# A change to a kernel

A Trainium2 kernel in raw Bass. Each change is traced through the code before it is run; then its result is given, and at the end why.

## The inputs

From the reference program:

~~~python
D_MODEL = 1024
BATCH = 1
SEQ = 1024
DEPTH = 1
MIX_WIDTH = D_MODEL
PLE_DIM = 256
DA_WIDTH = MIX_WIDTH // 2
DA_HEADS = 4
DA_V_DIM = DA_WIDTH // DA_HEADS
DA_HEAD_DIM = DA_V_DIM // 2
ROT_DIM = DA_HEAD_DIM // 4
ROPE_THETA = 500000.0
Q_BLOCK = 128
HG_WIDTH = MIX_WIDTH - DA_WIDTH
HG_HEADS = 4
HG_KEY_DIM = HG_WIDTH // HG_HEADS
HG_VAL_DIM = HG_WIDTH // HG_HEADS
CHUNK = 64
D_FF = 2816
CONV_WIDTH = 3
EPS = 1e-6
IN_SPLIT_SIZES = (
    DA_HEADS * 2 * DA_HEAD_DIM,
    DA_HEADS * 2 * DA_HEAD_DIM,
    DA_HEADS * DA_V_DIM,
    HG_HEADS * HG_KEY_DIM,
    HG_HEADS * HG_KEY_DIM,
    HG_HEADS * HG_KEY_DIM,
    HG_HEADS * HG_VAL_DIM,
    HG_HEADS * HG_VAL_DIM,
)
IN_COLS = sum(IN_SPLIT_SIZES)
IN_SPLIT_POINTS = tuple(int(c) for c in np.cumsum(IN_SPLIT_SIZES)[:-1])
HEAD_DIM = 64
CONV_HEADS = 4
ATTN_HEADS = 8
SGU_HEADS = 4
CONV_W = CONV_HEADS * HEAD_DIM
ATTN_W = ATTN_HEADS * HEAD_DIM
SGU_W = SGU_HEADS * HEAD_DIM
D_MIX = CONV_W + ATTN_W + SGU_W
def setup_inputs(seed=0):
    out = dict(first_inputs(seed))
    for name, value in second_inputs(seed + 1).items():
        if name != "x":
            out[name + "_2"] = value
    return out
def setup_inputs(seed=0):
    import zlib
    import numpy as np
    out = dict(_drawn_inputs(seed))
    spreads = {}
    factors = {'lam_q1': 64.0,
     'hg_lb_gamma': 3.104,
     'ffn_conv_b': 5.149,
     'norm_ple_g': 6.537,
     'q_norm_g_2': 5.144,
     'k_norm_g_2': 7.132,
     'sgu_norm_g_2': 6.376,
     'sgu_b_2': 4.696,
     'norm3_g_2': 36.358}
    for name, (base, spread) in spreads.items():
        noise = np.random.default_rng([zlib.crc32(name.encode()), seed]).standard_normal(out[name].shape)
        drawn = base * np.exp(spread * noise) if base else spread * noise
        out[name] = jnp.asarray(drawn.astype(out[name].dtype))
    for name, factor in factors.items():
        out[name] = (out[name] * factor).astype(out[name].dtype)
    return out
~~~

## The kernel

This version passes the check below. Parts that the changes do not touch are left out, as marked.

~~~python
import itertools
from contextlib import ExitStack
import numpy as np
import concourse.bass as bass
from concourse import mybir
F32 = mybir.dt.float32
F32R = mybir.dt.float32r
I32 = mybir.dt.int32
ALU = mybir.AluOpType
ACT = mybir.ActivationFunctionType
AX_X = mybir.AxisListType.X
P = 128
T = 1024
HALF = 512
KT = 8
# ... lines 16 to 75 left out
B_OF = ("T4", "T1", "T3", "B11", "T2", "B21", "B22")
# ... lines 77 to 112 left out
        self.before = [max([m for m in range(n) if self.slot[m] == self.slot[n]], default=None)
                       for n in range(self.entries)]
# ... lines 115 to 190 left out
SEGS = [seg for j in range(KT) for seg in
# ... lines 192 to 200 left out
def da_slots(h):
# ... lines 202 to 204 left out
    return [[steps.pop(0) for _ in range(n)] for n in (1, 1, 0) + (1, 2, 1) * (KT - 1) + (1, 1, 0)]
# ... lines 206 to 212 left out
def hg_slots(h):
    steps = filling(*hg_fill(h), 1)[0]
    counts = (5, 6, 3, 3, 2, 3, 2, 4, 2, 1, 2, 1, 2, 3, 2, 2, 2, 3)
    slots = [[steps.pop(0) for _ in range(n)] for n in counts]
    return slots
def out_fill():
    steps = filling(U_OUT, KT, 1, HEADS, 0, 51)[0]
    counts = (2, 5, 4, 3, 3, 3, 3, 3, 3, 3, 3, 3, 2, 3, 2, 2, 2, 2)
    return [[steps.pop(0) for _ in range(n)] for n in counts]
# ... lines 222 to 227 left out
def sb_slots(p):
# ... lines 229 to 233 left out
    return [[steps.pop(0) for _ in range(m)] for m in counts]
S_SUM = 13
def bass_two_blocks(nc, io):
    ctx = ExitStack()
    with ctx:
        def at(name, cols, off, dt=F32, parts=P):
            shape = [parts, *cols] if isinstance(cols, tuple) else [parts, cols]
            return nc.alloc_sbuf_tensor_at(name, shape, dt, offset=SBUF_BASE + off)
        def sem(name):
            return ctx.enter_context(nc.semaphore(name))
        KB = 1024
# ... lines 245 to 257 left out
        c_buf = at("c_buf", T, TMP + 8256)
        ss = at("ss", T, TMP + 8256 + 4096)
        CST = TMP + 8256 + 8192
        ident = at("ident", P, CST)
        cst = at("cst", 104, CST + 512)
        vec = at("vec", NVEC, CST + 928)
        VEC_END = CST + 928 + (4 * NVEC + 31) // 32 * 32
        der = at("der", NDER, VEC_END)
        SM_END = VEC_END + (4 * NDER + 31) // 32 * 32
        rows = at("rows", (2, 16), SM_END)
        dsum = at("dsum", (2, 2, KT), SM_END + 128)
        rsm = at("rsm", P, SM_END + 256)
        guard = at("guard", P, SM_END + 256 + 512)
        one = cst[:, 0:1]
        invf = cst[:, 4:5]
        lower_rows, upper_rows = cst[:, 72:104], cst[:, 56:88]
        heads = (cst[:, 24:56], cst[:, 8:40])
        S0 = 64 * KB
        spread = at("spread", T, -15 * KB)
        spread_g = at("spread_g", T, (64 + 48) * KB)
        xpart = [at(f"part{k}", T, (16 + 4 * k if k < 4 else 32 + 4 * k) * KB) for k in range(KT)]
        ma_hi = [at(f"ma_hi{k}", T, o * KB, F32R) for k, o in enumerate((-15, -11, -7, 64))]
        ma_lo = [at(f"ma_lo{k}", T, (128 + 4 * k) * KB, F32R) for k in range(HEADS)]
        mg_hi = [at(f"mg_hi{k}", T, S0 + o * KB, F32R) for k, o in enumerate((8, 12, 36, 52))]
        mg_lo = [at(f"mg_lo{k}", T, S0 + o * KB, F32R) for k, o in enumerate((4, 32, 48, 24))]
        dq = [at("dq_even", (2, T), S0), at("dq_odd", (2, T), 144 * KB)]
        dqs = [[at(f"dqs{m}_even", T, (152 + 4 * m) * KB, F32R) for m in range(2)],
# ... lines 285 to 292 stand in the diff
        de1 = at("de1", T, S0 + 24 * KB)
        dwt = at("dwt", (2, HALF), S0 + 32 * KB)
        cosm = at("cosm", T, S0 + 40 * KB)
        sinm = at("sinm", T, S0 + 44 * KB)
        ang = at("ang", T, S0 + 49 * KB)
        ang2 = at("ang2", 64, S0 + 53 * KB)
        ang0 = at("ang0", 64, S0 + 53 * KB + 256)
        angt = at("angt", 64, S0 + 53 * KB + 512)
        third_hi = at("third_hi", T, S0 + 24 * KB, F32R)
        third_lo = at("third_lo", T, S0 + 32 * KB, F32R)
        other_q = dvt[:, :, :].rearrange("p c e -> p (c e)")
        posi = at("posi", 64, S0 + 57 * KB, mybir.dt.int32)
        turn_ = [at("turn_sin", 64, S0 + 58 * KB), at("turn_cos", 64, S0 + 58 * KB + 256),
                 at("turn_neg", 64, S0 + 58 * KB + 512)]
        hq = [at("hq_even", T, S0), at("hq_odd", T, TMP)]
        hz = [[at("hzf_even", T, S0 + 4 * KB), at("hzb_even", T, S0 + 8 * KB)],
              [at("hzf_odd", T, TMP + 4 * KB), at("hzb_odd", T, TMP + 8256 + 4096)]]
        hv = at("hv", T, S0 + 12 * KB)
        hg = at("hg", T, S0 + 16 * KB)
        hvt = at("hvt", (KT, P), S0 + 20 * KB)
        hk = at("hk", (2, T), S0 + 24 * KB)
        hf_ = at("hf", (2, T), S0 + 32 * KB)
        hqd = at("hqd", (2, T), S0 + 40 * KB)
        hdec = at("hdec", 2 * (T - 8), S0 + 48 * KB)
        hatt = at("hatt", T, S0 + 56 * KB)
        hkd = at("hkd", (KT, P), S0 + 60 * KB)
# ... lines 319 to 410 left out
        pieces = (slice(0, HALF), slice(HALF, HALF + HALF // 2), slice(HALF + HALF // 2, T))
        def ring(tile, r):
            return tile[:, r // 2, r % 2 * HALF:(r % 2 + 1) * HALF]
        ps = ctx.enter_context(nc.psum_tensor("ps", [P, 8, HALF], F32))
# ... lines 415 to 431 left out
        x_out = sem("x_out")
        out_done = sem("out_done")
        h_hi = sem("h_hi")
        h_lo = sem("h_lo")
        sq_ready = sem("sq_ready")
        ss_ready = sem("ss_ready")
        ss_zero = sem("ss_zero")
        st_sum = sem("st_sum")
        st_var = sem("st_var")
        st_root = sem("st_root")
        st_inv = sem("st_inv")
        st_bc = sem("st_bc")
        fac_out = sem("fac_out")
        fac_in = sem("fac_in")
        qk_fac_out = sem("qk_fac_out")
        qk_fac_in = sem("qk_fac_in")
        guarded = sem("guarded")
        rstd_ready = sem("rstd_ready")
        dve_step = sem("dve_step")
        act_step = sem("act_step")
        x_done = sem("x_done")
        xf_ready = sem("xf_ready")
        pos_in = sem("pos_in")
        pool_step = sem("pool_step")
        ang_ready = sem("ang_ready")
        cs_ready = sem("cs_ready")
# ... lines 458 to 465 stand in the diff
        lam_exp = sem("lam_exp")
        swapped = sem("swapped")
        qk_ready = sem("qk_ready")
        v_tr = sem("v_tr")
        v_ready = sem("v_ready")
        scored = sem("scored")
        max_ready = sem("max_ready")
        exp_done = sem("exp_done")
        w_ready = sem("w_ready")
        w_tr = sem("w_tr")
        wt_ready = sem("wt_ready")
        o_mm = sem("o_mm")
        o_half = sem("o_half")
        o_out = sem("o_out")
        o_sq = sem("o_sq")
        mix_ready = sem("mix_ready")
        hmask_in = sem("hmask_in")
        sig_done = sem("sig_done")
        ksum_ready = sem("ksum_ready")
        q_first = sem("q_first")
        k_decayed = sem("k_decayed")
        k_joined = sem("k_joined")
        decayed = sem("decayed")
        lvl_mm = sem("lvl_mm")
        att_put = sem("att_put")
        kd_tr = sem("kd_tr")
# ... lines 492 to 554 left out
        qk_high = sem("qk_high")
# ... lines 556 to 561 left out
        def _(sp_):
# ... lines 563 to 573 left out
            for u in range(2, 5):
                load_mix(u)
            for n, order in enumerate((2, 0, 1)):
                sp_.wait_ge(cs_ready, n + 1)
                sp_.dma_start(rope[order].rearrange("f (b t) -> (f b) t", t=64), turn_[order][:, :]
                              ).then_inc(cs_out, 16)
            sp_.wait_ge(cs_clear, 3)
            sp_.wait_ge(cs_out, 48)
            for n, m, r in ((2, sinm, 0), (0, sinm, 8), (2, sinm, 64), (0, sinm, 72), (1, cosm, 0),
                            (1, cosm, 8), (1, cosm, 64), (1, cosm, 72)):
                sp_.dma_start(m[r:r + 8, :], rope[n]).then_inc(cs_in, 16)
            sp_.wait_ge(acc_free, half_no(U_DA, 1))
            for r in (0, 64):
                sp_.dma_start(ang[r:r + 8, :], dq[0][r + 8:r + 16, 1, :]).then_inc(swapped, 16)
                sp_.dma_start(ang[r + 8:r + 16, :], dq[0][r:r + 8, 1, :]).then_inc(swapped, 16)
            def swap_rows(h, i):
                t = 1 - i
                sp_.wait_ge(acc_free, half_no(U_DA + 3 * h + i, 1))
                if i:
                    sp_.wait_ge(qk_ready, 2 * h + 1)
                elif h > 1:
                    sp_.wait_ge(st_sum, N_DA + h - 1)
                else:
                    sp_.wait_ge(qk_ready, 2)
                for r in (0, 64):
                    sp_.dma_start(ang[r:r + 8, :], dq[h % 2][r + 8:r + 16, t, :]).then_inc(swap_dma, 16)
# ... lines 600 to 609 stand in the diff
                sp_.dma_start(factors[i], rsm[0:P:16, :]).then_inc(fac_out, 16)
                sp_.wait_ge(fac_out, 16 * (i + 1))
                sp_.wait_ge(mix_ready, i)
                if i >= HEADS:
                    sp_.wait_ge(decayed, 14 * (i - HEADS + 1))
                sp_.dma_start((spread_g if i >= HEADS else spread)[:, :], factors[i].rearrange("(o c) t -> o (c t)", o=1).to_broadcast([P, T])
                              ).then_inc(fac_in, 16)
            for u in range(5, 7):
                load_mix(u)
            for h in range(1, HEADS):
                swap_rows(h, 0)
                load_mix(U_DA + 3 * h + 4)
                if h > 1:
                    spread_factors(N_DA + h - 2)
                swap_rows(h, 1)
                load_mix(U_DA + 3 * h + 5)
                pad_queries(h)
                load_mix(U_DA + 3 * h + 6)
            spread_factors(N_DA + HEADS - 2)
            def weights(name, u0, n, cols=(T, T), first=0, skip=0):
                src = io[name]
                def load(i, s, u):
                    sp_.wait_ge(w_split, u - 1)
                    sp_.dma_start(w_raw[:, s, 0:cols[s]],
                                  src[bass.ds(2 * i + s + skip, 1), :, 0:cols[s]].rearrange("u p n -> (u p) n")
                                  ).then_inc(w_in[s], 16)
# ... lines 636 to 779 left out
                sp_.dma_start(qk_factors[p - 1].rearrange("r g c -> (r g) c"), hsm[0:P:8, :]).then_inc(qk_fac_out, 16)
                sp_.wait_ge(qk_fac_out, 16 * p)
                sp_.wait_ge(qk2_ready, 2 * p)
                for t in range(2):
                    for hh in range(2):
                        src = qk_factors[p - 1, :, 2 * t + hh, :].rearrange("(o r) c -> o r c", o=1)
                        sp_.dma_start(spread_qk[64 * hh:64 * hh + 64, t, :].rearrange("p (r c) -> p r c", r=4),
                                      src.to_broadcast([64, 4, T // 4])).then_inc(qk_fac_in, 16)
            for u in range(U_SB, U_OUT2):
                p, t = divmod(u - U_SB, 3)
                if t == 2 and 2 <= p <= HEADS:
                    spread_qk_factors(p - 1)
                sp_.wait_ge(w_split, u - 1)
                sp_.dma_start(w_raw[:, u % 2, :], io["w_mix2"][u - U_SB]).then_inc(w_in[u % 2], 16)
            weights("w_out2", U_OUT2, KT)
            feed_forward_weights(FF2, of2, "w_f1", "w_f2", "p2", "w_ple2", U_PLE2)
            weights("w_ple2", U_PLE2, KT, first=1, skip=NE)
            sp_.wait_ge(x_done, 2 * KT + 2)
            sp_.dma_start(io["out"][:, KT - 1, pieces[2]], x[:, KT - 1, pieces[2]]).then_inc(out_done, 16)
            sp_.wait_ge(out_done, 16 * (KT + 2))
        @block.gpsimd
        def _(pool):
            pool.memset(der[:, DER["zero"]:DER["zero"] + 1], 0.0).then_inc(der_ready, 1)
            pool.wait_ge(der_ready, 1)
            zero = der[:, DER["zero"]:DER["zero"] + 1]
            pool.memset(sinm[:, :], 0.0).then_inc(cs_clear, 1)
# ... lines 806 to 813 stand in the diff
                        if calm:
                            pool.wait_ge(w_ready, calm[0])
                        pool.wait_ge(w_in[s], 16 * (turn + 1))
                        pool.wait_ge(acc_full, half_no(u - 2, 1))
                        nc.gpsimd.tensor_tensor(w_hi[:, s, 0:cols[s]], w_raw[:, s, 0:cols[s]],
                                                zero.to_broadcast([P, cols[s]]), ALU.add).then_inc(w_hi_done, 1)
                    pool.wait_ge(w_hi_done, u + 1)
                    if calm:
                        pool.wait_ge(w_ready, calm[1])
                    nc.gpsimd.tensor_tensor(w_lo[:, s, 0:cols[s]], w_raw[:, s, 0:cols[s]],
                                            w_hi[:, s, 0:cols[s]].bitcast(F32), ALU.subtract).then_inc(w_split, 1)
                if u0 == 0:
                    for u in range(n, U_HG + 5):
                        one_unit(u, u % 2, u // 2, False, da_calm(u) if u > 5 else None)
                else:
                    with pool.Fori(0, n // 2, 1) as i:
                        for s in range(2):
                            one_unit(u0 + 2 * i + s, s, u0 // 2 + i, False)
            def split_ahead(u):
                s = u % 2
                pool.wait_ge(w_in[s], 16 * (u // 2 + 1))
                pool.wait_ge(acc_full, half_no(u - 2, 1))
                nc.gpsimd.tensor_tensor(w_hi[:, s, :], w_raw[:, s, :], zero.to_broadcast([P, T]),
                                        ALU.add).then_inc(w_hi_done, 1)
                pool.wait_ge(w_hi_done, u + 1)
                nc.gpsimd.tensor_tensor(w_lo[:, s, :], w_raw[:, s, :], w_hi[:, s, :].bitcast(F32),
# ... lines 840 to 948 left out
            def step(ins):
                ins.then_inc(pool_step, 1)
                pool_steps[0] += 1
                pool.wait_ge(pool_step, pool_steps[0])
# ... lines 953 to 965 left out
            def first_low(u, hi, lo):
                pool.wait_ge(w_hi_done, u + 1)
                nc.gpsimd.tensor_tensor(lo, w_raw[:, u % 2, :], hi.bitcast(F32), ALU.subtract).then_inc(w_split, 1)
# ... lines 969 to 990 left out
        def _(pe):
            mm = nc.tensor.matmul
            def k_step(u, hf, k, s, hi, lo, nk, bank=None, free=None, at_=None):
# ... lines 994 to 1001 left out
                cols = slice(hf * HALF, hf * HALF + HALF)
                wh, wl = w_hi[:, s, k * P:(k + 1) * P], w_lo[:, s, k * P:(k + 1) * P]
                mm(ps[:, bank, :], wh, hi[:, k, cols], start=(n == 0), stop=False)
                mm(ps[:, bank, :], wh, lo[:, k, cols], start=False, stop=False)
                last = mm(ps[:, bank, :], wl, hi[:, k, cols], start=False, stop=(n == nk - 1))
# ... lines 1007 to 1009 left out
            def gemm_half(u, hf, s, hi, lo, nk, wait_k=None, first=0, end=None):
                for k in range(first, nk if end is None else end):
                    if wait_k:
                        wait_k(k)
                    k_step(u, hf, k, s, hi, lo, nk)
# ... lines 1015 to 1017 left out
            def fill_out(slot):
                for u, hf, k in slot:
# ... lines 1020 to 1029 left out
                    cols = slice(hf * HALF, hf * HALF + HALF)
                    wh, wl = w_hi[:, u % 2, k * P:(k + 1) * P], w_lo[:, u % 2, k * P:(k + 1) * P]
                    mm(out, wh, ma_hi[k][:, cols], start=(k == 0), stop=False)
                    mm(out, wh, ma_lo[k][:, cols], start=False, stop=False)
                    last = mm(out, wl, ma_hi[k][:, cols], start=False, stop=(k == HEADS - 1))
                    if k == HEADS - 1:
                        last.then_inc(acc_full, 1)
            def gated_half(u, hf, k):
# ... lines 1038 to 1042 left out
                cols = slice(hf * HALF, hf * HALF + HALF)
                wh, wl = w_hi[:, u % 2, k * P:(k + 1) * P], w_lo[:, u % 2, k * P:(k + 1) * P]
                mm(ps[:, bank, :], wh, mg_hi[k][:, cols], start=(k == 0), stop=False)
                mm(ps[:, bank, :], wh, mg_lo[k][:, cols], start=False, stop=False)
                last = mm(ps[:, bank, :], wl, mg_hi[k][:, cols], start=False, stop=(k == HEADS - 1))
                if k == HEADS - 1:
                    last.then_inc(acc_full, 1)
            def gemm(u, s, hi, lo, nk, wait_k=None):
                gemm_half(u, 0, s, hi, lo, nk, wait_k)
                gemm_half(u, 1, s, hi, lo, nk)
            def gemm_loop(u0, n, hi, lo, nk, wait_k=None, first=0):
                with pe.Fori(first, n // 2, 1) as i:
                    for s in range(2):
                        gemm(u0 + 2 * i + s, s, hi, lo, nk, wait_k if s == 0 else None)
            def head_sums(bank=7):
                for g, src in enumerate((c_buf, ss)):
                    for r in range(4):
                        last = mm(ps[32 * r:32 * r + 32, bank, 0:256], heads[g], src[:, 256 * r:256 * r + 256],
                                  start=g == 0, stop=g == 1, skip_group_check=True)
                last.then_inc(st_sum, 1)
            def head_bcast(n):
                pe.wait_ge(st_inv, n + 1)
                for g, bank in enumerate((4, 2)):
                    for r in (0, 2, 1, 3):
                        rows_ = slice(64 * (r // 2), 64 * (r // 2) + 64)
                        for hh in range(2):
                            at_ = 32 * r + 16 * g + 8 * hh
                            last = mm(ps[64 * hh:64 * hh + 64, bank + r // 2, 256 * (r % 2):256 * (r % 2) + 256],
# ... lines 1071 to 1073 left out
            def row_sums(*sources, first=0, more=False):
                for n, src in enumerate(sources):
                    ends = n + 1 == len(sources)
                    for half, ones in enumerate((lower_rows, upper_rows)):
                        for r in range(4):
                            c = 2 * r + half
                            last = mm(ps[32 * r:32 * r + 32, 7, first:first + P], ones, src[:, c * P:(c + 1) * P],
                                      start=half == 0 and n == 0, stop=half == 1 and ends and not more,
                                      skip_group_check=True)
                if more:
                    for r in range(4):
                        last = mm(ps[32 * r:32 * r + 32, 7, first:first + P], guard[:, 32 * r:32 * r + 32],
# ... lines 1086 to 1091 left out
            def row_bcast(n, bank, src=rsm):
                pe.wait_ge(st_inv, n + 1)
                for c in (0, 4, 1, 5, 2, 6, 3, 7):
                    rows_ = slice(64 * (c // 4), 64 * (c // 4) + 64)
                    last = mm(ps[:, bank + c // 4, (c % 4) * P:(c % 4 + 1) * P],
# ... lines 1097 to 1104 left out
            def product_step(ff, of, q, i, j, bank, start, stop, done):
                r = ff.place(ff.entry(q, i))
                w = slice(j * P, (j + 1) * P)
                wh, wl = ring(w_hi, r)[:, w], ring(w_lo, r)[:, w]
                hi, lo = of.block(B_OF[i], j, 0), of.block(B_OF[i], j, 1)
                mm(ps[:, bank, :], wh, hi, start=start, stop=False, skip_group_check=True)
                mm(ps[:, bank, :], wh, lo, start=False, stop=False, skip_group_check=True)
                last = mm(ps[:, bank, :], wl, hi, start=False, stop=stop, skip_group_check=True)
# ... lines 1113 to 1131 left out
            def downward(ff, of, g, at_):
# ... lines 1133 to 1141 left out
                for jj, m in enumerate(ms):
# ... lines 1143 to 1145 left out
                    hi, lo = (of.ring[n % 3][t][:, jj, :] for t in range(2))
                    for c in range(4):
# ... lines 1148 to 1150 left out
                        w = slice(c * P, (c + 1) * P)
                        wh, wl = ring(w_hi, r)[:, w], ring(w_lo, r)[:, w]
                        ends = jj == len(ms) - 1
                        mm(out, wh, hi, start=(jj == 0 and at_ in (0, 1, 4, 5)), stop=False, skip_group_check=True)
                        mm(out, wh, lo, start=False, stop=False, skip_group_check=True)
                        last = mm(out, wl, hi, start=False, stop=(ends and at_ not in (0, 1, 4)),
# ... lines 1157 to 1159 left out
            def embed(ff, v):
                n = ff.pair0 + ff.n_pairs - 1
                for h in range(2):
                    r = ff.place(ff.emb_entry(v, h))
                    pe.wait_ge(e_lo, ff.emb_entry(v, h) + 1)
                    for t in range(2):
                        for hf in range(2):
# ... lines 1167 to 1175 left out
                            c = slice(hf * HALF, (hf + 1) * HALF)
                            out = ps[:, ff.emb_bank(e), :]
                            w = [slice((PT * t + k) * P, (PT * t + k + 1) * P) for k in range(PT)]
                            for k in range(PT):
                                if e == 0:
                                    pe.wait_ge(p_hi, 2 * ff.turn + k + 1)
                                mm(out, ring(w_lo, r)[:, w[k]], e_hi[:, k, c], start=(k == 0), stop=False)
                                mm(out, ring(w_hi, r)[:, w[k]], e_hi[:, k, c], start=False, stop=False)
                            for k in range(PT):
                                if e == 0:
                                    pe.wait_ge(p_lo, 2 * ff.turn + k + 1)
                                last = mm(out, ring(w_hi, r)[:, w[k]], e_lo_[k][:, c], start=False,
# ... lines 1188 to 1228 left out
            def first_steps(u, k, free=None):
                def pair(hf, i):
                    t = slice(hf * HALF, (hf + 1) * HALF)
                    w = slice(k * P, (k + 1) * P)
                    mm(ps[:, 2 * u + hf, :], (w_hi, w_hi, w_lo)[i][:, u, w], (a_hi, a_lo, a_hi)[i][:, k, t],
# ... lines 1234 to 1244 left out
            def third_step(hf, k):
                cols, w = slice(hf * HALF, hf * HALF + HALF), slice(k * P, (k + 1) * P)
                out = ps[:, (4, 7)[hf], :]
                mm(out, third_hi[:, w], a_hi[:, k, cols], start=(k == 0), stop=False)
                mm(out, third_hi[:, w], a_lo[:, k, cols], start=False, stop=False)
                last = mm(out, third_lo[:, w], a_hi[:, k, cols], start=False, stop=(k == KT - 1))
# ... lines 1251 to 1258 left out
                for hf in range(2):
                    k_step(0, hf, k, 0, a_hi, a_lo, KT, hf)
                if k == 1:
                    first_steps(1, 0)
                else:
                    second_step(k - 1)
            pe.wait_ge(param_in, 32)
            pe.wait_ge(ss_ready, KT)
            row_sums(ss)
            second_step(KT - 1)
            pe.wait_ge(w_split, U_DA + 3)
            for k in range(2):
                third_step(0, k)
            row_bcast(N_MIX, 5)
            for hf in range(2):
                for k in range(0 if hf else 2, KT):
                    third_step(hf, k)
            pe.wait_ge(lam_ready, 1)
            pe.wait_ge(rstd_ready, 1)
            mm(ps[:, 5, 0:2], one[0:64, :].to_broadcast([64, P]), der[0:64, DER["lamp"]:DER["lamp"] + 2],
               start=True, stop=True).then_inc(lam_mm, 1)
            def scores(h, qt, m):
                g = KT * h + qt
                t = slice(qt * P, (qt + 1) * P)
                if g:
                    pe.wait_ge(exp_done, 2 * (g - 1) + m + 1)
                for hf in range(2):
# ... lines 1286 to 1294 stand in the diff
                if g or r:
                    pe.wait_ge(wt_ready, 2 * g + r)
                for c in range(4):
                    last = nc.tensor.transpose(ps[:, 6, c * P:(c + 1) * P],
                                               de0[:, g % 2, (4 * r + c) * P:(4 * r + c + 1) * P],
                                               ident[:, :])
                last.then_inc(w_tr, 1)
            def weigh(h, qt, r):
                g = KT * h + qt
                if qt == 4 and r == 0:
                    pe.wait_ge(o_out, 2 * h + 1)
                pe.wait_ge(wt_ready, 2 * g + r + 1)
                for c in range(4):
                    last = mm(ps[:, 7, (qt % 4) * P:(qt % 4 + 1) * P], dvt[:, 4 * r + c, :],
                              dwt[:, r, c * P:(c + 1) * P], start=(r == 0 and c == 0), stop=(r == 1 and c == 3))
                last.then_inc(o_mm if r else o_half, 1)
            def values_turned(h):
                pe.wait_ge(acc_free, half_no(U_DA + 3 * h + 2, 1))
                pe.wait_ge(exp_done, 2 * KT * h)
                transposes(dv, 4, v_tr)
            for hf in range(2):
                for k in range(KT):
                    k_step(U_DA + 3, hf, k, 1, a_hi, a_lo, KT, hf, half_no(U_DA, 1))
            pe.wait_ge(lam_exp, 1)
            values_turned(0)
# ... lines 1320 to 1326 stand in the diff
                    scores(h, qt, 0)
                    fill(slots[3 * qt])
                    if qt == 0:
                        if h:
                            values_turned(h)
                        fill(slots[1])
                        pe.wait_ge(v_ready, h + 1)
                        scores(h, 0, 1)
                        if h:
                            da_sums(h - 1)
                        fill(slots[2])
                        continue
                    scores(h, qt, 1)
                    turn_weights(h, qt - 1, 0)
                    if qt > 1:
                        weigh(h, qt - 2, 1)
                    fill(slots[3 * qt + 1])
                    turn_weights(h, qt - 1, 1)
                    weigh(h, qt - 1, 0)
                    fill(slots[3 * qt + 2])
                turn_weights(h, KT - 1, 0)
                weigh(h, KT - 2, 1)
                fill(slots[3 * KT])
                turn_weights(h, KT - 1, 1)
                weigh(h, KT - 1, 0)
                fill(slots[3 * KT + 1])
                weigh(h, KT - 1, 1)
                fill(slots[3 * KT + 2])
            for h in range(HEADS):
# ... lines 1356 to 1369 left out
                for c in range(KT):
                    last = mm(ps[:, 4 + c // 4, (c % 4) * P:(c % 4 + 1) * P], hatt[:, c * P:(c + 1) * P],
# ... lines 1372 to 1376 left out
                for l in range(LEVELS):
                    for g in range(2):
# ... lines 1379 to 1384 left out
                        for c in range(4 * g, 4 * g + 4):
                            for b in range(0, P, size):
                                last = mm(ps[b:b + size, (4, 2)[l % 2] + g, (c % 4) * P + b:(c % 4) * P + b + size],
# ... lines 1388 to 1392 left out
                for d in range(2):
# ... lines 1394 to 1403 left out
                    for c in range(KT):
                        last = mm(ps[:, 4 + c // 4, (c % 4) * P:(c % 4 + 1) * P], hkd[:, c, :],
# ... lines 1406 to 1412 left out
                for c in range(KT):
                    t = slice(c * P, (c + 1) * P)
# ... lines 1415 to 1419 left out
                    for n, (lhs, rhs) in enumerate(parts):
                        last = mm(ps[:, 6 + c // 4, (c % 4) * P:(c % 4 + 1) * P], lhs, rhs,
# ... lines 1422 to 1498 left out
            def logits(p, n):
                j, k0, w, _ = SEGS[n]
                s = NSEG * p + n
                for hh in range(2):
                    if s >= 2:
                        pe.wait_ge(sa_done, 2 * (s - 2) + hh + 1)
                    r = slice(64 * hh, 64 * hh + 64)
                    mm(ps[:, 2 + 2 * (s % 2) + hh, 0:w], sk[p % 2][r, 0, j * P:(j + 1) * P],
# ... lines 1507 to 1516 left out
            def values(p, n):
# ... lines 1518 to 1522 left out
                for b in range(w // P):
                    for hh in range(2):
                        r = slice(64 * hh, 64 * hh + 64)
                        last = mm(ps[r, 7, (j % 4) * P:(j % 4 + 1) * P], svt[:, k0 // P + b, r],
# ... lines 1527 to 1586 left out
            def gate_mix(j):
# ... lines 1588 to 1590 left out
                for hh in range(2):
                    for c in range(KT):
                        last = mm(ps[:, 4 + 2 * hh + c // 4, (c % 4) * P:(c % 4 + 1) * P], gvt[:, j, c, :],
# ... lines 1594 to 1637 left out
        def _(dve):
# ... lines 1639 to 1642 left out
            def step(ins):
                ins.then_inc(dve_step, 1)
                steps[0] += 1
                dve.wait_ge(dve_step, steps[0])
# ... lines 1647 to 1721 left out
                stt(a_lo[:, k, :], x[:, k, :], col("norm_mix", k), a_hi[:, k, :].bitcast(F32), ALU.mult,
                    ALU.subtract).then_inc(h_lo, 1)
            def first_sum(k):
                dve.wait_ge(sq_ready, k + 1)
                if k == 1:
                    tt(ss[:, :], sq[:, 0, 0:T], sq[:, 1, 0:T], ALU.add).then_inc(ss_ready, 2)
                else:
                    dve.wait_ge(ss_ready, k)
                    tt(ss[:, :], ss[:, :], sq[:, k % 2, 0:T], ALU.add).then_inc(ss_ready, 1)
            dve.wait_ge(vec_in, 16)
            first_low(0)
            dve.wait_ge(w_hi_done, 1)
            tt(w_lo[:, 0, :], w_raw[:, 0, :], w_hi[:, 0, :].bitcast(F32), ALU.subtract).then_inc(w_split, 1)
            first_low(1)
            first_low(2)
            angles()
            first_sum(1)
            for k in range(3, KT):
                first_low(k)
                first_sum(k - 1)
            first_sum(KT - 1)
            row_inverse(N_MIX, 1.0 / T)
            products()
            dve.wait_ge(rstd_ready, 1)
            leave(U_DA, dq[0][:, 1, :])
            leave(U_DA + 1, dq[0][:, 0, :], 0, 2)
# ... lines 1748 to 1754 stand in the diff
                ts(rows[:, m, 1:2], rows[:, m, 0:1], -0.125, None, ALU.mult).then_inc(max_ready, 1)
            def combine(h, qt):
                g = KT * h + qt
                r = g % 2
                dve.wait_ge(exp_done, 2 * g + 2)
                step(nc.vector.reciprocal(rows[:, r, 5:6], dsum[:, h % 2, 1, qt:qt + 1]))
                step(stt(rows[:, r, 6:7], rows[:, r, 5:6], dcol("neg_lam"), dsum[:, h % 2, 0, qt:qt + 1],
                         ALU.mult, ALU.mult))
                stt(de0[:, r, :], de1[:, :], rows[:, r, 6:7], de0[:, r, :], ALU.mult,
                    ALU.add).then_inc(w_ready, 1)
            def turn_first(t):
                dve.wait_ge(acc_free, half_no(U_DA + 1 - t, 1))
                tt(de0[0:80, t, :], dq[0][0:80, t, :], cosm[0:80, :], ALU.mult).then_inc(dve_step, 1)
                steps[0] += 1
            def rotate_first(t):
                other = ang[0:80, :] if t else other_q[0:80, :]
                dve.wait_ge(swapped if t else swap_dma, 64)
                step(tt(other, other, sinm[0:80, :], ALU.mult))
                tt(dq[0][0:80, t, :], de0[0:80, t, :], other, ALU.add).then_inc(qk_ready, 1)
                dve.wait_ge(qk_ready, 2 - t)
            def rotate(h, t, part):
                qk, other = dq[h % 2][0:80, t, :], ang[0:80, :]
                if part == 0:
                    dve.wait_ge(swap_dma, 64 * (2 * h + 1 - t))
                    step(tt(other, other, sinm[0:80, :], ALU.mult))
                elif part == 1:
                    step(tt(qk, qk, cosm[0:80, :], ALU.mult))
                else:
                    tt(qk, qk, other, ALU.add).then_inc(qk_ready, 1)
# ... lines 1784 to 1792 stand in the diff
                dve.wait_ge(fac_in, 16 * (h + 1))
                stt(mix[:, h, :], mix[:, h, :], dcol("subln"), spread[:, :], ALU.mult,
                    ALU.mult).then_inc(mix_ready, 1)
            turn_first(1)
            turn_first(0)
            leave_half(U_DA + 2, 0, dv[:, :], 4)
            dve.wait_ge(dve_step, steps[0])
            rotate_first(1)
            rotate_first(0)
            for t in (1, 0):
                for m in range(2):
                    low(0, t, m)
            leave_half(U_DA + 2, 1, dv[:, :], 7)
            bounds()
            leave(U_DA + 3, dq[1][:, 1, :])
            for h in range(HEADS):
                u_next = da_fill(h)[0]
                slots = da_slots(h)
                if h + 1 < HEADS:
                    next_ = [dq[(h + 1) % 2][:, 0, :], dv[:, :], dq[h % 2][:, 1, :] if h + 2 < HEADS else hq[0][:, :]]
                else:
                    next_ = [hz[0][0][:, :], hz[0][1][:, :]]
                for qt in range(KT):
                    if qt:
                        combine(h, qt - 1)
                    row_max(h, qt, 0)
# ... lines 1819 to 1858 left out
            def mix_low(k, lo, hi):
                dve.wait_ge(f_hi, F_MIX + k + 1)
                tt(lo[:, :], mix[:, k, :], hi[:, :].bitcast(F32), ALU.subtract).then_inc(f_lo, 1)
            def add_part(slot):
                for u, hf in finished(slot, HEADS):
                    k, c = u - U_OUT, slice(hf * HALF, (hf + 1) * HALF)
# ... lines 1865 to 1871 left out
            for h in range(HEADS):
# ... lines 1873 to 1894 left out
                for d in range(2):
# ... lines 1896 to 1901 left out
                    ins = tt(hqd[:, 1 - d, :], hqh[:, :], hf_[:, d, :], ALU.mult)
                ins.then_inc(q_first, 1)
# ... lines 1904 to 1970 left out
                for d in range(2):
# ... lines 1972 to 1976 left out
                    for a, c in zip(order[:-1], order[1:]):
                        kv = ps[:, 4 + a // 4, (a % 4) * P:(a % 4 + 1) * P]
                        dst = hk[:, d, c * P:(c + 1) * P]
                        if a == order[0]:
                            ins = nc.vector.tensor_copy(dst, kv)
                        else:
                            ins = stt(dst, hk[:, d, a * P:(a + 1) * P],
                                      far[:, first + KT * d + a:first + KT * d + a + 1], kv, ALU.mult, ALU.add)
                        if c == order[-1]:
                            ins.then_inc(state_ready, 1)
                        else:
                            step(ins)
# ... lines 1989 to 2003 left out
            def add_to_x(u, k, old=None, bank=0):
                for hf in range(2):
                    c = slice(hf * HALF, (hf + 1) * HALF)
# ... lines 2007 to 2112 left out
            def block_low(ff, of, n):
                g = n // 7
                if g < len(ff.groups):
                    d = len(ff.groups[g])
                    hi, lo = of.ring[n % 3]
                    dve.wait_ge(block_hi, ff.block0 + n + 1)
                    tt(lo[:, 0:d, :], of.wait_[n % 2][:, 0:d, :], hi[:, 0:d, :].bitcast(F32),
# ... lines 2120 to 2125 left out
            def downs(ff, of, h, gain):
# ... lines 2127 to 2134 left out
                for g in range(len(ff.groups)):
                    for at_ in range(7):
                        if g + 1 == len(ff.groups) and at_ == 6:
                            for j in range(2):
                                r = slice(2 * j, 2 * j + 2)
# ... lines 2140 to 2142 left out
                            for j in range(2):
                                r = slice(2 * j, 2 * j + 2)
# ... lines 2145 to 2200 left out
            def gated_tile(q):
# ... lines 2202 to 2219 left out
                ins = tt(uv[:, 1, :], upper if q else uv[:, 1, :], rstd[:, HALF:T], ALU.mult)
                if q:
                    step(ins)
                else:
                    ins.then_inc(gated, 1)
# ... lines 2225 to 2227 left out
                if q in (2, 4, 6, 8):
                    differences(slice(q // 2 - 1, q // 2))
# ... lines 2230 to 2251 left out
            def embedding(u0, turn, rs):
# ... lines 2253 to 2257 left out
                for k in range(KT - 1 if turn else KT):
# ... lines 2259 to 2266 left out
                    for hf in range(2):
                        c = slice(hf * HALF, (hf + 1) * HALF)
                        dve.wait_ge(pg_sig, 2 * (KT * turn + k) + hf + 1)
                        ins = tt(c_buf[:, c], emb[k][:, c], pad_a[:, 0, c], ALU.mult)
                        if hf == 0:
                            ins.then_inc(dve_step, 1)
                            steps[0] += 1
                        else:
                            step(ins)
# ... lines 2276 to 2323 left out
            def remains(p, n, hh):
                _, _, w, masked = SEGS[n]
# ... lines 2326 to 2335 left out
            def weights(p, n, hh):
                _, _, w, masked = SEGS[n]
# ... lines 2338 to 2389 left out
            def gate_bias(j):
                dve.wait_ge(gs_mm, j + 1)
                for hh in range(2):
                    r = slice(64 * hh, 64 * hh + 64)
# ... lines 2394 to 2454 left out
            for q in range(FF2.n_pairs):
                if q in (2, 3):
                    differences(slice(2 * q - 4, 2 * q - 2))
# ... lines 2458 to 2465 left out
        def _(act):
            def av(out, in_, f, **kw):
                return nc.scalar.activation(out, in_, f, **kw)
            steps = [0]
            def step(ins):
                ins.then_inc(act_step, 1)
                steps[0] += 1
                act.wait_ge(act_step, steps[0])
# ... lines 2474 to 2543 left out
            for r in (0, 64):
                act.dma_start(other_q[r:r + 8, :], dq[0][r + 8:r + 16, 0, :]).then_inc(swap_dma, 16)
                act.dma_start(other_q[r + 8:r + 16, :], dq[0][r:r + 8, 0, :]).then_inc(swap_dma, 16)
# ... lines 2547 to 2556 left out
            def turned(h, qt, r):
                g = KT * h + qt
                act.wait_ge(w_tr, 2 * g + r + 1)
                if g:
                    act.wait_ge(o_mm if r else o_half, g)
                av(dwt[:, r, :], ps[:, 6, :], ACT.Copy).then_inc(wt_ready, 1)
                if r == 0 and qt == 4:
                    output_half(h, 0)
            def output_half(h, hf):
                act.wait_ge(o_mm, KT * h + 4 * hf + 4)
                av(mix[:, h, hf * HALF:(hf + 1) * HALF], ps[:, 7, :], ACT.Copy).then_inc(o_out, 1)
            def high_q(h, m):
                act.wait_ge(qk_ready, 2 * h + 2)
                r = slice(64 * m, 64 * m + 64)
                av(dqs[h % 2][m][r, :], dq[h % 2][r, 0, :], ACT.Copy).then_inc(qk_high, 1)
            def high_k(h, m):
                act.wait_ge(qk_ready, 2 * h + 1)
                r, o = slice(64 * m, 64 * m + 64), slice(64 * (1 - m), 64 * (1 - m) + 64)
                if h:
                    av(dkk[h % 2][m][o, :], dq[h % 2][r, 1, :], ACT.Copy)
                av(dkk[h % 2][m][r, :], dq[h % 2][r, 1, :], ACT.Copy).then_inc(qk_high, 1)
            def value_rows(h):
                act.wait_ge(v_tr, h + 1)
                if h:
                    act.wait_ge(o_mm, KT * h)
                av(dvt[:, :, :], banks(4).rearrange("p (c e) -> p c e", c=KT), ACT.Copy).then_inc(v_ready, 1)
            for m in range(2):
# ... lines 2584 to 2597 stand in the diff
                    if qt == 1:
                        turned(h, 0, 0)
                    for m in range(2):
                        exps(h, qt, m)
                        if qt > 1 or qt and m:
                            turned(h, qt - 1, m)
                    if qt == 1 and h:
                        row_sqrt(N_DA + h - 1)
                    if qt in (3, 4) and h + 1 < HEADS:
                        high_k(h + 1, qt - 3)
                    elif qt in (5, 6) and h + 1 < HEADS:
                        high_q(h + 1, qt - 5)
                turned(h, KT - 1, 0)
                turned(h, KT - 1, 1)
                if h + 1 < HEADS:
                    act.wait_ge(qk_ready, 2 * h + 4)
                output_half(h, 1)
                act.wait_ge(o_out, 2 * h + 2)
                if h:
                    act.wait_ge(st_sum, N_DA + h)
                av(ang[:, :], mix[:, h, :], ACT.Square).then_inc(o_sq, 1)
            act.dma_start(hmask[:, :, :], io["hmask"]).then_inc(hmask_in, 16)
            def mix_high(k, hi):
                act.wait_ge(mix_ready, max(k + 1, HEADS))
                av(hi[:, :], mix[:, k, :], ACT.Copy).then_inc(f_hi, 1)
            def weights_high(u):
                act.wait_ge(w_in[u % 2], 16 * (u // 2 + 1))
# ... lines 2625 to 2907 left out
            def embedding(u0, turn, n):
                row_sqrt(n)
                keep_rstd(n, 2 if turn else 5)
                for k in range(KT - 1 if turn else KT):
                    for hf in range(2):
                        c = slice(hf * HALF, (hf + 1) * HALF)
# ... lines 2914 to 2961 left out
            def out_rows(p, n):
                j, _, _, masked = SEGS[n]
                if j % 4 == 3 and (j < 4 or not masked):
                    act.wait_ge(so_mm, 2 * (NSEG * p + n) + 2)
                    c = slice(j // 4 * HALF, (j // 4 + 1) * HALF)
# ... lines 2967 to 3151 left out
~~~

## The check

Each version is built for the chip and then run in the instruction-level simulator with its race detector on. The run must end, and the outputs must be finite and agree with the reference within bounds. A version can fail by a data race, a semaphore race, a deadlock, NaN or inf, wrong values, a read of memory that it has not written, or a refusal by the build. The simulator fills memory that was never written with NaN and refuses most reads of bytes that still belong to an earlier tile.

## Change 1, to the kernel above

~~~diff
--- before.py
+++ after.py
@@ -285,8 +285,11 @@
                [at(f"dqs{m}_odd", T, TMP + 8256 + 4096 * m, F32R) for m in range(2)]]
         dkk = [[at(f"dkk{m}_even", T, S0 + (53 + 4 * m) * KB, F32R) for m in range(2)],
                [at(f"dkk{m}_odd", T, TMP + 4096 * m, F32R) for m in range(2)]]
-        dkl = [at("dkl_even", T, S0 + 4 * KB, F32R), at("dkl_odd", T, 148 * KB, F32R)]
-        dqz = [at("dqz0", T, S0 + 28 * KB, F32R), at("dqz1", T, S0 + 36 * KB, F32R)]
+        dkl = [[at(f"dkl{m}_{n}", HALF, o[m], F32R) for m in range(2)]
+               for n, o in (("even", (S0 + 36 * KB, S0 + 6 * KB)), ("odd", (S0 + 38 * KB, 150 * KB)))]
+        dqc = at("dqc", T, S0 + 28 * KB, F32R)
+        def map_rows(m):
+            return slice(64 * m, 64 * m + 64), slice(64 * (1 - m), 64 * (1 - m) + 64)
         dv = at("dv", T, S0 + 8 * KB)
         dvt = at("dvt", (KT, P), S0 + 12 * KB)
         de0 = at("de0", (2, T), S0 + 16 * KB)
@@ -458,8 +461,7 @@
         cs_clear = sem("cs_clear")
         cs_out = sem("cs_out")
         cs_in = sem("cs_in")
-        z_clear = sem("z_clear")
-        z_in = sem("z_in")
+        copied_in = sem("copied_in")
         swap_dma = sem("swap_dma")
         der_ready = sem("der_ready")
         lam_mm = sem("lam_mm")
@@ -600,10 +602,10 @@
                     sp_.dma_start(ang[r + 8:r + 16, :], dq[h % 2][r:r + 8, t, :]).then_inc(swap_dma, 16)
             def pad_queries(h):
                 sp_.wait_ge(qk_high, 4 * h + 4)
-                sp_.wait_ge(scored, 2 * KT * h)
+                sp_.wait_ge(scored, 4 * KT * h)
                 for m in range(2):
-                    r = slice(64 * m, 64 * m + 64)
-                    sp_.dma_start(dqz[m][r, :].bitcast(F32), dqs[h % 2][m][r, :].bitcast(F32)).then_inc(z_in, 16)
+                    r, o = map_rows(m)
+                    sp_.dma_start(dqc[o, :].bitcast(F32), dqs[h % 2][m][r, :].bitcast(F32)).then_inc(copied_in, 16)
             def spread_factors(n):
                 i = SPREAD.index(n)
                 sp_.wait_ge(st_inv, n + 1)
@@ -806,8 +808,6 @@
             pool.memset(cosm[:, :], 1.0).then_inc(cs_clear, 1)
             pool.memset(ang[:, :], 0.0).then_inc(cs_clear, 1)
             pool.memset(other_q, 0.0).then_inc(cs_clear, 1)
-            for m in range(2):
-                pool.memset(dqz[m][:, :].bitcast(F32), 0.0).then_inc(z_clear, 1)
             def split(u0, n, cols=(T, T)):
                 def one_unit(u, s, turn, high_there, calm=None):
                     if not high_there:
@@ -1286,9 +1286,10 @@
                     mm(ps[:, 2 + 2 * m + hf, :], dqs[h % 2][m][:, t], dkk[h % 2][m][:, hf * HALF:(hf + 1) * HALF],
                        start=True, stop=False)
                 for hf in range(2):
-                    last = mm(ps[:, 2 + 2 * m + hf, :], dqz[m][:, t], dkl[h % 2][:, hf * HALF:(hf + 1) * HALF],
-                              start=False, stop=True)
-                last.then_inc(scored, 1)
+                    r = map_rows(hf)[0]
+                    q = dqs[h % 2][m] if hf == m else dqc
+                    last = mm(ps[:, 2 + 2 * m + hf, :], q[r, t], dkl[h % 2][m][r, :], start=False, stop=True)
+                    last.then_inc(scored, 1)
             def turn_weights(h, qt, r):
                 g = KT * h + qt
                 pe.wait_ge(w_ready, g + 1)
@@ -1320,7 +1321,7 @@
             for h in range(HEADS):
                 slots = da_slots(h)
                 pe.wait_ge(qk_low, 2 * h + 2)
-                pe.wait_ge(z_in, 32 * (h + 1))
+                pe.wait_ge(copied_in, 32 * (h + 1))
                 if h == 0:
                     pe.wait_ge(qk_ready, 2)
                 for qt in range(KT):
@@ -1748,7 +1749,7 @@
             dve.wait_ge(cs_in, 128)
             def row_max(h, qt, m):
                 g = KT * h + qt
-                dve.wait_ge(scored, 2 * g + m + 1)
+                dve.wait_ge(scored, 4 * g + 2 * m + 2)
                 step(nc.vector.reduce_max(rows[:, m, 0:1], banks(2 + 2 * m), AX_X))
                 if g:
                     dve.wait_ge(exp_done, 2 * (g - 1) + m + 1)
@@ -1784,9 +1785,14 @@
                     dve.wait_ge(qk_ready, 2 * h + 2 - t)
             def low(h, t, m):
                 dve.wait_ge(qk_high, 4 * h + 2 * (1 - t) + m + 1)
-                r, o = slice(64 * m, 64 * m + 64), slice(64 * (1 - m), 64 * (1 - m) + 64)
+                r, o = map_rows(m)
                 hi = (dkk if t else dqs)[h % 2][m][r, :].bitcast(F32)
-                ins = tt(dkl[h % 2][r, :] if t else dqs[h % 2][m][o, :], dq[h % 2][r, t, :], hi, ALU.subtract)
+                if t:
+                    for hf in range(2):
+                        c = slice(hf * HALF, (hf + 1) * HALF)
+                        ins = tt(dkl[h % 2][m][map_rows(hf)[0], :], dq[h % 2][r, 1, c], hi[:, c], ALU.subtract)
+                else:
+                    ins = tt(dqs[h % 2][m][o, :], dq[h % 2][r, 0, :], hi, ALU.subtract)
                 if m:
                     ins.then_inc(qk_low, 1)
             def da_norm(h):
@@ -2584,14 +2590,13 @@
                 high_k(0, m)
             for m in range(2):
                 high_q(0, m)
-            act.wait_ge(z_clear, 2)
             for m in range(2):
                 r, o = slice(64 * m, 64 * m + 64), slice(64 * (1 - m), 64 * (1 - m) + 64)
                 act.wait_ge(qk_high, m + 1)
                 av(dkk[0][m][o, :], dkk[0][m][r, :].bitcast(F32), ACT.Copy)
             for m in range(2):
-                r = slice(64 * m, 64 * m + 64)
-                av(dqz[m][r, :], dq[0][r, 0, :], ACT.Copy).then_inc(z_in, 16)
+                r, o = map_rows(m)
+                av(dqc[o, :], dq[0][r, 0, :], ACT.Copy).then_inc(copied_in, 16)
             for h in range(HEADS):
                 value_rows(h)
                 for qt in range(KT):
~~~

### Trace

1. Hunks in order.
   - Allocation: `dkl` becomes four 2 KiB tiles. Even is at S0+36K and S0+6K, odd at S0+38K and 150K. `dqc` (4 KiB) is at S0+28K, and `map_rows` is new.
   - Semaphores: `z_clear` and `z_in` go; `copied_in` comes.
   - SP `pad_queries`: `scored` threshold 2·KT·h becomes 4·KT·h; destination is `dqc[o]`.
   - Pool: two `dqz` memsets removed.
   - PE `scores`: 64-row second matmuls into banks 2+2m+hf, with two `scored` increments per call.
   - PE head start: waits on `copied_in`.
   - DVE `row_max`: waits 4g+2m+2.
   - DVE `low`: the key case is split in two column halves.
   - ACT: the `z_clear` wait goes; copies go to `dqc[o]`.

2. Arithmetic of the low-key term. For m=0, `low` puts key columns 0:512 in rows 0:64 of `dkl[0]` and columns 512:1024 in rows 64:128, both from `dq[0:64,1,c]`. For m=1 the sources are rows 64:128. In `scores`, m=0 hf=0 uses `dqs[0][0:64]`, the high query of map 0. With hf=1, `dqc[64:128]` is used, and `map_rows(0)[1]` is 64:128, filled from rows 0:64 of the query: map 0 again. For m=1, hf=0 uses `dqc[0:64]`, filled with map 1, and hf=1 uses `dqs[1][64:128]`. Each half lands in bank 2+2m+hf, the bank of the first product's same key half. The sum equals the old zero-padded product.

3. Operand rules on PE. Both operands start at partition 0 or 64 with K=64, M=128, N=512, which is one bank. Can two row tiles collide in a bank? The order is full→bank 2+2m, full→3+2m, rows 0:64→2+2m, rows 64:128→3+2m. The two half-height matmuls target different banks, so the Trainium skill's warning on different row tiles in one bank is not met; full-height matmuls use all row groups, and matmuls start and complete in program order. Each bank gets `start=True` once, then one accumulating write over the same 128×512 elements.

4. `scored` counts. g=0: m=0 ends at 2, m=1 at 4; `row_max` waits 2 and 4. g=9, m=1: 4·9+4=40, and the wait is 36+2+2=40. Last, g=31, m=1: 128 against 124+4=128. The call order is m=0 then m=1 for every qt, including qt=0. `pad_queries(1)` waits 32, which is 8 query tiles × 4, the whole of head 0. For h=3 it is 96, again exact. Whether left-out lines also wait on `scored` cannot be seen.

5. `copied_in`. Head 0: two ACT copies at 16 each give 32, and PE waits 32. Head 1: two DMAs add 32, and PE waits 64. These are full sums, so no partial completion satisfies them. The next head's DMAs need `scored` 32h, after PE passed its former `copied_in` wait, so increments of different heads do not mix. `dqc` has both row halves written before PE reads, so no zero fill is needed.

6. Is `dqc` overwritten while in use? It is now shared by both maps. The last read in head h−1 is m=1, hf=0 at qt=7; the threshold 4·KT·h counts that matmul and the one after it. For the DMA source, `qk_high` 4h+4 covers both high-query writes, and `low` writes only the `o` rows of `dqs` while the DMA reads rows `r`.

7. Overlap of `dkl` with `dq`. `dq_even` covers S0..S0+8K, so its key plane is S0+4K..8K; `dkl1_even` sits on key columns 512:1024. `dq_odd` covers 144K..152K, and `dkl1_odd` likewise sits on columns 512:1024 of its key plane. Does m=1 destroy data still needed? The m=1, hf=0 write goes to rows 0:64, columns 512:1024 of the key plane. That is what m=0, hf=1 reads, immediately before it on DVE in the printed head-0 order `for m in range(2)`. The write follows the read on a strict FIFO. Further, the input start moves from partition 0 to 64, so under the Trainium skill's model of held Vector instructions the later one starts only after earlier ones finish.

8. Continuing there: m=1, hf=0 reads rows 64:128, columns 0:512, untouched. m=1, hf=1 reads rows 64:128, columns 512:1024 and writes those same bytes element for element; `tensor_tensor` has no two-port mode that would reorder the halves. The preceding instruction wrote rows 0:64 only, so no unsynchronised read-after-write arises.

9. Other readers of the overwritten key half: ACT's `high_k(h,0)` reads `dq[0:64,1,:]` up to twice, with `qk_high` on the second copy. `low(h,1,1)` waits 4h+2, behind both. In head 0 the opposite rows come from `dkk`, not `dq`. The swap DMAs finish before `qk_ready`. The loop's calls to `low` are left out; the printed `high_k(h + 1, qt - 3)` order is m=0 then m=1, and `qk_low` sits on m=1.

10. Reuse of `dkl` across heads. `dkl0_even` is S0+36K..38K and `dkl0_odd` S0+38K..40K, disjoint. Low keys of head h+1 use the parity last read in head h−1, and DVE has passed `row_max(h−1,7,1)` on `scored`. Leaving keys of head h+2 over `dq[h%2][:,1,:]` formerly met live `dkl` on all 4 KiB; it now meets only the upper 2 KiB, with the same last reader. `dwt` ends at S0+36K, `cosm` starts at S0+40K, and `third_lo` ends at S0+36K, so the neighbours are clear. `de1` ends where `dqc` starts, S0+28K.

11. Removed waits and operands. The `z_clear` wait guarded only the Pool zeros of `dqz`, now gone; the following ACT copies still wait on `qk_high`, and their query source was awaited by `high_q` through `qk_ready` 2. The later aliases `hk` and `hf` belong to the next stage; their producers' waits are not printed, though the old tiles there also lived to the last scores. Both DVE inputs in `low` start at partition 64m, one quadrant, as in the query case. `qk_low` is on the last half for m=1, behind the other three key writes in FIFO order. PE waits 2h+2. All four key blocks are written before use.

12. Weighing: no certain fault appears. The riskiest new access is `low(h,1,1)` writing into map 0's key rows; it is closed by `qk_high` 4h+2 and DVE order after `low(h,1,0)`. What remains open is left-out `scored` waits or loop order. The forecast is a pass.

Verdict before the run: it passes the check (chance of passing: 87 in 100).

### Result

The version failed with a data race.

~~~text
RaceCondition: Single-core race (core 0)
WRITE(dkl1_even_108) without proper synchronization with prior op READ(dq_even_97) which is DVE instruction #41, but this WRITE is only synchronized with DVE instructions through #39.
Prior Instruction I-18702 : DVE TensorTensor out=[dt.float32r@dkl0_even_107_set+32768:[[512, 64], [1, 512]]] in=[dt.float32@dq_even_97_set+1536:[[2048, 64], [1, 512]], dt.float32@dkk0_even_103_set+512:[[1024, 64], [1, 512]]] op=AluOpType.subtract 
Current Instruction I-18704 : DVE TensorTensor wait:S[qk_high]>=2 out=[dt.float32r@dkl1_even_108_set:[[512, 64], [1, 512]]] in=[dt.float32@dq_even_97_set+132096:[[2048, 64], [1, 512]], dt.float32@dkk1_even_104_set+65536:[[1024, 64], [1, 512]]] op=AluOpType.subtract 
~~~

## Why change 1 failed

Another version passed the same check. Against the failing version:

~~~diff
--- before.py
+++ after.py
@@ -1791,6 +1791,8 @@
                     for hf in range(2):
                         c = slice(hf * HALF, (hf + 1) * HALF)
                         ins = tt(dkl[h % 2][m][map_rows(hf)[0], :], dq[h % 2][r, 1, c], hi[:, c], ALU.subtract)
+                    if m == 0:
+                        step(ins)
                 else:
                     ins = tt(dqs[h % 2][m][o, :], dq[h % 2][r, 0, :], hi, ALU.subtract)
                 if m:
~~~

The message names the pair. In `low(0, 1, 0)`, the `hf=1` subtraction (I-18702) reads `dq_even` at element 1536: partition 0, key columns 512:1024. `dkl1_even` lies at `S0 + 6 * KB`, on exactly those key columns. `low(0, 1, 1)` with `hf=0` (I-18704) then writes rows 0:64 of it. Its only wait is `qk_high` >= 2, an ACT count that says nothing about DVE #41. The DVE is known complete only through #39, likely the last add of `rotate_first`.

In the earlier kernel `dkl` also lay over the key plane. Each map wrote `dkl[h % 2][r, :]` over the rows that the same instruction read, so no write met the input of another subtraction in `low`.

The repair's `step(ins)` at `m == 0` increments `dve_step` and waits for it, so the read has finished before the write is issued. That is a real ordering, not a silenced check.

The deciding rule comes from the message: queue order on DVE does not count as synchronisation. The Trainium skill's model of held Vector instructions differs here. The input start moves from partition 0 to 64 (element 132096 = 64 × 2048 + 1024) and the output start from 64 to 0, so the later instruction starts only after the earlier one has finished. By that model a chip is not harmed; not run.

On a chip. Only the checker objects to this; by the code and the pages no harm to the result on a chip follows (not run).

The trace in hindsight. Step 7 found the exact pair and closed it wrongly: "The write follows the read on a strict FIFO." It took order on one queue, plus the model of held instructions, as enough for the race detector. For two such DVE instructions the check in force demands a wait or an explicit drain between them, and no step asked which DVE instructions had been waited for.

The printed code showed the need. DVE's `step` increments `dve_step` and waits for it between dependent DVE operations. The code between the two subtractions in `low` holds no such wait, only `qk_high`. The printed head-0 loop, `for t in (1, 0)` over `low(0, t, m)`, puts them back to back.

Step 12 repeated the error by naming `low(h,1,1)` as closed by `qk_high` "and DVE order after `low(h,1,0)`". Step 9 used `qk_high` rightly for ACT's reads, but that does not cover the DVE read in `low(0, 1, 0)`. The arithmetic in steps 2 and 4 and the held-instruction reading in step 7 stand.

To carry over. When a tile is moved so that one DVE instruction writes bytes that an earlier DVE instruction reads, look for a DVE completion wait between the two. Under this race detector, queue order and the held-instruction model do not replace it.
